# A change to a kernel

A Trainium2 kernel in raw Bass. Each change is traced through the code before it is run; then its result is given, and at the end why.

## The inputs

From the reference program:

~~~python
D_MODEL = 1024
BATCH = 1
SEQ = 256
DEPTH = 1
MLA_HEADS = 8
MLA_Q_RANK = 384
MLA_KV_RANK = 256
MLA_NOPE = 64
MLA_ROPE = 32
MLA_V = 64
ROPE_BASE = 10000.0
DIFF_HEADS = 4
DIFF_D = 64
IN_SPLITS = (MLA_Q_RANK, MLA_KV_RANK, MLA_ROPE,
             2 * DIFF_HEADS * DIFF_D, 2 * DIFF_HEADS * DIFF_D, DIFF_HEADS * 2 * DIFF_D)
IN_WIDTH = sum(IN_SPLITS)
IN_OFFSETS = tuple(int(v) for v in np.cumsum(IN_SPLITS)[:-1])
REL_BUCKETS = 32
REL_MAX_DIST = 128
MEM_LEN = 256
MEM_HEADS = 4
MEM_HEAD_DIM = D_MODEL // MEM_HEADS
D_FF = 2816
Q_BLOCK = 128
ALPHA = (2.0 * DEPTH) ** 0.25
BETA = (8.0 * DEPTH) ** -0.25
LN_EPS = 1e-5
RMS_EPS = 1e-6
DEPTH_2 = 2
HEAD_DIM = 64
N_HEADS = D_MODEL // HEAD_DIM
HEADS_A = (N_HEADS * 3) // 8
HEADS_B = N_HEADS // 4
HEADS_C = N_HEADS - HEADS_A - HEADS_B
D_A = HEADS_A * HEAD_DIM
D_B = HEADS_B * HEAD_DIM
D_C = HEADS_C * HEAD_DIM
D_MIX = D_A + D_B + D_C
D_PROJ = 2 * D_A + 2 * D_B + 3 * D_C
CONV_A_WIDTH = 31
CONV_C_WIDTH = 3
def setup_inputs(seed=0):
    out = dict(first_inputs(seed))
    for name, value in second_inputs(seed + 1).items():
        if name != "x":
            out[name + "_2"] = value
    for name, value in third_inputs(seed + 2).items():
        if name != "x":
            out[name + "_3"] = value
    return out
def setup_inputs(seed=0):
    import zlib
    import numpy as np
    out = dict(_drawn_inputs(seed))
    spreads = {}
    factors = {'q_norm_g': 8.0,
     'kv_norm_g': 8.0,
     'lam_q1': 3.017,
     'lam_k1': 4.56,
     'lam_q2': 2.973,
     'lam_k2': 4.108,
     'diff_norm_g': 3.338,
     'b_gate': 4.084,
     'norm1_g_3': 8.0,
     'q_norm_g_3': 8.0,
     'k_norm_g_3': 8.0,
     'conv_b_3': 8.0,
     'd_skip_3': 200.0,
     'ssd_norm_g_3': 8.0,
     'norm2_g_3': 8.0,
     'w_peer_q_3': 3.755,
     'peer_keys1_3': 3.769,
     'peer_keys2_3': 3.819,
     'peer_u_3': 4.098,
     'peer_v_3': 3.735}
    for name, (base, spread) in spreads.items():
        noise = np.random.default_rng([zlib.crc32(name.encode()), seed]).standard_normal(out[name].shape)
        drawn = base * np.exp(spread * noise) if base else spread * noise
        out[name] = __import__('jax').numpy.asarray(drawn.astype(out[name].dtype))
    for name, factor in factors.items():
        out[name] = (out[name] * factor).astype(out[name].dtype)
    return out
~~~

## The kernel

This version passes the check below. Parts that the changes do not touch are left out, as marked.

~~~python
import math
from contextlib import ExitStack
import numpy as np
import concourse.bass as bass
from concourse import mybir
from concourse.alu_op_type import AluOpType as ALU
F32 = mybir.dt.float32
F32R = mybir.dt.float32r
U32 = mybir.dt.uint32
ACT = mybir.ActivationFunctionType
AX = mybir.AxisListType
P = 128
D = 1024
SEQ = 256
NT = SEQ // P
KD = D // P
# ... lines 17 to 39 left out
    def __init__(self, kind, slot, tile, cols, ends, split, widths=(), nk=0):
        self.kind, self.slot, self.tile, self.cols, self.split = kind, slot, tile, cols, split
# ... lines 42 to 46 left out
def plan():
    stages = {}
    slot = tile = 0
    def add(name, kind, cols, ends, split, **more):
        nonlocal slot, tile
        stages[name] = Stage(kind, slot, tile, cols, ends, split, **more)
        slot, tile = slot + len(cols), tile + len(ends)
    def tok(name, nk, widths, split=True):
# ... lines 55 to 61 left out
    def rows(name, nk, split=False):
        add(name, "rows", [SLOT] * nk, [nk, nk], split)
    def feat(name, ntile, split=True):
# ... lines 65 to 95 left out
    rows("ssdo", INNER // P, True)
# ... lines 97 to 147 left out
def pack_stream(x):
# ... lines 149 to 151 left out
        slot, c0 = s.slot, 0
# ... lines 153 to 206 left out
    s = STAGES["ssdo"]
# ... lines 208 to 288 left out
def build(nc, wstream, rows, mixrow, cols, diag, consts, relb, keys, x_tok, xT_in, memT_in, ws, out, tbuf):
    ctx = ExitStack()
    with ctx:
# ... lines 292 to 294 left out
        def S(name):
            if name not in sems:
                sems[name] = ctx.enter_context(nc.semaphore(name))
            return sems[name]
# ... lines 299 to 301 left out
        xpair = sb("xpair", [P, 2, KD, SEQ], F32R)
# ... lines 303 to 342 left out
        def weights(pe, s, turn=0):
            split, o = ORDER[s]
            if split:
                pe.wait_ge(S("w_lo"), o + 1 + LOOP * turn)
                return wpair[:, 0, o % PAIRS], wpair[:, 1, o % PAIRS]
            pe.wait_ge(S(f"loaded{s % RING}"), 16 * (s // RING + 1))
            return (ring[:, s % RING],)
        class Splitter:
# ... lines 351 to 370 left out
            def cover(self, name, n=-1, more=2):
                st = STAGES[name]
                if st.split:
                    end = min(st.ends[n] + more, RUN_END[st.slot])
                    self.to(ORDER[end - 1][1] + 1)
# ... lines 376 to 379 left out
        def products(pe, out_, a, b, start, stop_, signal=None):
            terms = [(0, 0), (0, 1), (1, 0)] if len(a) == 2 else [(0, 0)]
            for n, (i, j) in enumerate(terms):
                last = n == len(terms) - 1
                mm = pe.matmul(out_, a[i], b[j], start=start and n == 0, stop=stop_ and last)
                if last and signal is not None:
                    mm.then_inc(S(signal), 1)
                else:
                    release(mm)
        def part(w, c):
            return [a[:, c] for a in w]
        def bank(g, t):
            return psum[:, 2 * (g % 2) + t, :]
        held = []
        def hold(slot):
            held.append(slot)
# ... lines 396 to 422 left out
        QORDER += [("norm1", 4), ("qk3", 8), ("oa3", 4), ("xs", 8), ("y3", 8), ("mix3", 4), ("norm2", 4),
# ... lines 424 to 430 left out
        def pe_tok(pe, name, src, ns=range(8)):
            s = STAGES[name]
            slot = ([s.slot] + s.ends)[ns[0]]
            for n, w in enumerate(s.widths):
                if n not in ns:
                    continue
# ... lines 437 to 440 left out
                for k0 in range(0, s.nk, kper):
                    ks = range(k0, min(k0 + kper, s.nk))
                    ws_ = weights(pe, slot)
                    for k in ks:
                        x_part(pe, k)
                    for t in range(NT):
                        for k in ks:
                            rhs = part(ws_, slice((k - k0) * w, (k - k0 + 1) * w))
                            end = k == s.nk - 1
                            products(pe, bank(g, t)[:, 0:w], src(k, t), rhs, k == 0, end,
                                     f"lin_done{t}" if end else None)
                    hold(slot)
                    slot += 1
        def pe_tok_piece(pe, name, src, i):
# ... lines 455 to 461 left out
            ws_ = weights(pe, s.slot + i)
            ks = range(j * kper, (j + 1) * kper)
            for t in range(NT):
                for k in ks:
                    end = k == s.nk - 1
                    products(pe, piece_bank(t), src(k, t), part(ws_, slice((k - ks[0]) * HALF, (k - ks[0] + 1) * HALF)),
                             k == 0, end, f"lin_done{t}" if end else None)
            hold(s.slot + i)
        def piece_bank(t):
            return psum[:, 2 + t, :]
        def pe_feat(pe, name, src, after=None, middle=None):
            s = STAGES[name]
            for n in range(s.ntile):
# ... lines 475 to 477 left out
                for t in range(2):
                    for j in range(2):
                        slot = s.slot + 4 * n + 2 * t + j
                        w = weights(pe, slot)
                        for k in range(KD):
                            x_part(pe, k)
                            products(pe, bank(g, t)[:, j * SEQ:(j + 1) * SEQ], part(w, slice(k * P, (k + 1) * P)),
                                     [x_[:, k, :] for x_ in src], k == 0, k == KD - 1,
                                     f"lin_done{t}" if j == 1 and k == KD - 1 else None)
                        hold(slot)
# ... lines 488 to 491 left out
        def pe_transpose(pe, name, srcs, ready=None):
            for i, group in enumerate(srcs):
                if ready is not None and i % ready[2] == 0:
                    pe.wait_ge(S(ready[0]), ready[1] + i // ready[2] + 1)
                q = Q[name] + i
                if q >= 2:
                    pe.wait_ge(S(f"tr_out{q % 2}"), q // 2)
                for j, src in enumerate(group):
                    r = src.shape[-1]
                    mm = pe.transpose(psum[0:r, 6 + q % 2, j * P:(j + 1) * P], src, ident)
                    if j == 0 and len(group) > 1:
                        release(mm)
                mm.then_inc(S("tr_done"), 1)
# ... lines 505 to 511 left out
        def pairs(src, n=KD):
            return [[src[:, t, c * P:(c + 1) * P] for c in range(c0, min(c0 + 2, n)) for t in range(NT)]
                    for c0 in range(0, n, 2)]
# ... lines 515 to 525 left out
        X_ORDER = ["ffn0", "ln1", "o", "mix", "ln2", "memo", "ln3", "n1_0", "mix_0", "n2_0", "n1_1", "mix_1", "n2_1", "norm1",
                   "mix3", "norm2"]
        def quarter(i):
            return slice(4 * (i % 2), 4 * (i % 2) + 4), tt(i // 2)
# ... lines 530 to 533 left out
        def x_block(name, i, a):
            if name in NORMS:
                f, t = quarter(i)
                return xpair[:, a, f, t], psum[:, quarter_bank(name, i), :].rearrange("p (c s) -> p c s", c=4)
            return xpair[:, a, 2 * i:2 * i + 2, :], psum[:, 6 + (Q[name] + i) % 2, :].rearrange("p (c s) -> p c s", c=2)
# ... lines 539 to 568 left out
        def pe_ffn(pe, name):
            s = STAGES[name]
            n, f0 = NF, FT0[name]
            def up(f, i=0):
# ... lines 573 to 575 left out
                for j in range(2):
                    slot = s.slot + up_slot(f) + j
                    w = weights(pe, slot, i)
                    for k in range(KD):
                        x_part(pe, k)
                        products(pe, b[:, j * SEQ:(j + 1) * SEQ], part(w, slice(k * P, (k + 1) * P)),
                                 [xpair[:, a, k, :] for a in (0, 1)], k == 0, k == KD - 1,
                                 "hid_done" if j == 1 and k == KD - 1 else None)
                    hold(slot)
            def down(f, i=0):
                slot = s.slot + down_slot(f)
                w = weights(pe, slot, i)
# ... lines 588 to 590 left out
                for nn in range(2):
                    for t in range(NT):
                        products(pe, bank(s.tile + nn, t), [hpair[:, a, (f0 + f) % 2, tt(t)] for a in (0, 1)],
                                 part(w, slice(nn * HALF, (nn + 1) * HALF)), f == 0, False,
                                 "down_done" if nn + t == 2 else None)
                hold(slot)
# ... lines 597 to 611 left out
        def pe_last_downs(pe, s, h, slots):
            ws_ = []
            for t, nn, j in ((0, 0, 0), (0, 1, 0), (0, 0, 1), (0, 1, 1), (1, 0, 0), (1, 0, 1), (1, 1, 0), (1, 1, 1)):
                if (t, nn) == (0, 0):
                    ws_.append(weights(pe, slots[j]))
                    pe.wait_ge(S("hid_out"), h + j + 1)
                products(pe, bank(s.tile + nn, t), [hpair[:, a, (h + j) % 2, tt(t)] for a in (0, 1)],
                         part(ws_[j], slice(nn * HALF, (nn + 1) * HALF)), False, j == 1,
                         f"lin_done{t}" if j == 1 else None)
            for slot in slots:
                hold(slot)
        H0 = FT0["peer"]
        D0 = H0 - 2 * (H0 // NF)
        def pe_peer_up(pe, f, i=0, step=0, ks=range(KD)):
            s = STAGES["peer"]
            slot = s.slot + peer_up(f)
            if ks[0] == 0:
                pe.wait_ge(S("hid_act"), H0 + f - 1 + step * i)
                weights(pe, slot, i)
            w = [wpair[:, a, ORDER[slot][1] % PAIRS] for a in (0, 1)]
            for k in ks:
                x_part(pe, k)
                products(pe, psum[:, 4 + f % 2, 0:SEQ], part(w, slice(k * P, (k + 1) * P)),
                         [xpair[:, a, k, :] for a in (0, 1)], k == 0, k == KD - 1,
                         "hid_done" if k == KD - 1 else None)
            if ks[-1] == KD - 1:
                hold(slot)
        def pe_peer_down(pe, h, f, i=0, step=0):
            s = STAGES["peer"]
            slot = s.slot + peer_down(f)
            w = weights(pe, slot, i)
            pe.wait_ge(S("hid_out"), H0 + h + 1 + step * i)
            for nn in range(2):
                for t in range(NT):
                    products(pe, bank(s.tile + nn, t), [hpair[:, a, h % 2, tt(t)] for a in (0, 1)],
                             part(w, slice(nn * HALF, (nn + 1) * HALF)), h == 0, False,
                             "down_done" if nn + t == 2 else None)
            hold(slot)
# ... lines 650 to 675 left out
        def loop_tiles(eng, split, name, step):
# ... lines 677 to 694 left out
            split.cover(name, more=1)
# ... lines 696 to 829 left out
        def halves(h):
            return slice(h * HALF, (h + 1) * HALF)
        class Rows:
            def __init__(self, dve, chain, stage, scale):
                self.dve, self.chain, self.s, self.scale = dve, chain, STAGES[stage], scale
            def add(self, t, h):
                r = res[:, t, halves(h)]
                self.dve.wait_ge(S(f"lin_done{t}"), self.s.tile + h + 1)
                self.dve.scalar_tensor_tensor(out=r, in0=bank(self.s.tile + h, t), scalar=self.scale, in1=r, op0=ALU.mult,
# ... lines 839 to 841 left out
            def stats(self, t, h):
                self.added(t, h)
                self.chain.mark(self.dve.bn_stats(bst[:, t, 6 * h:6 * h + 6], res[:, t, halves(h)]))
# ... lines 845 to 851 left out
            def rms(self, name, t, h, dst):
                self.dve.scalar_tensor_tensor(out=dst[:, t, halves(h)], in0=res[:, t, halves(h)],
                                              scalar=rstd[:, t:t + 1], in1=row_of(name)[:, halves(h)], op0=ALU.mult,
                                              op1=ALU.mult).then_inc(S("normed"), 1)
            def layer(self, name, t, h):
                r, row = res[:, t, halves(h)], row_of(name)
                self.chain(self.dve.scalar_tensor_tensor(out=r, in0=r, scalar=mv[:, t, 0:1], in1=row[:, halves(h)],
                                                         op0=ALU.subtract, op1=ALU.mult))
                self.dve.scalar_tensor_tensor(out=r, in0=r, scalar=rstd[:, t:t + 1], in1=row[:, D:][:, halves(h)],
# ... lines 861 to 863 left out
            def row_used(self, name):
                self.normed(name, 1)
                self.dve.nop().then_inc(S("row_used"), 1)
# ... lines 867 to 907 left out
        def act_sqrt(act, name):
            i = NORMS.index(name)
            act.activation(spare, eps_col, ACT.Sqrt)
            for t in range(NT):
                one = slice(t, t + 1)
                if name in LAYER:
                    act.wait_ge(S("norm_ms"), 2 * LAYER.index(name) + t + 1)
                    act.activation(sd[:, one], ms[:, one], ACT.Sqrt).then_inc(S("norm_sd"), 1)
                    continue
                for h in range(2):
# ... lines 918 to 921 left out
                    act.activation(hn[:, t, halves(h)], res[:, t, halves(h)], ACT.Square,
# ... lines 923 to 1111 left out
        mix3 = region(23552, NT, 1024)
# ... lines 1113 to 1126 left out
        def y_pair(i, a):
            return xpair[:, a, 2 * (i % 4):2 * (i % 4) + 2, :]
        def y_bank(i):
            return psum[:, 6 + (Q["y3"] + i) % 2, :].rearrange("p (c s) -> p c s", c=2)
        ssdo_at = ORDER[STAGES["ssdo"].slot][1]
# ... lines 1132 to 1172 left out
        def tt(t):
            return slice(t * P, (t + 1) * P)
# ... lines 1175 to 1187 left out
        MLA = Attn("mla", two, 8, True, lambda h, t: [qT[0:96, h, tt(t)]], lambda h: [kT[0:96, h, :]],
                   lambda h, k: vm[:, k, h, :], MLA_V, bias_mla)
        DIFF = Attn("diff", two, 8, True, lambda h, t: [qkdT[d_at(h)[0], d_at(h)[1], tt(t)]],
                    lambda h: [qkdT[d_at(h)[0], 4 + d_at(h)[1], :]], lambda h, k: vd[:, k, h // 2, :], P, bias_diff)
        MEM = Attn("mem", two, 4, False, lambda h, t: [mqT[:, 2 * h + c, tt(t)] for c in range(2)],
                   lambda h: [mkT[:, 2 * h + c, :] for c in range(2)],
                   lambda h, k: mvv[:, k, h * 256:(h + 1) * 256], 256, None, 256 ** -0.5)
        MOBA = Attn("moba", moba_pair, 16, True, lambda h, t: [q3T[m_at(h), h // 2, tt(t)]],
# ... lines 1196 to 1287 left out
        def _(pe):
            X = [xpair[:, a] for a in (0, 1)]
            def xt(k, t):
                return [x_[:, k, tt(t)] for x_ in X]
            def of(b, c0=0):
                return lambda k, t: [b[:, c0 + k, tt(t)]]
# ... lines 1294 to 1305 left out
            pe_transpose(pe, "cq", [[cq[:, t, c * P:(c + 1) * P] for c in (0, 1) for t in range(NT)],
# ... lines 1307 to 1312 left out
            for name, src in (("q", qm), ("k", km)):
                pe_transpose(pe, name, [[src[:, t, h, :] for h in (2 * i, 2 * i + 1) for t in range(NT)]
# ... lines 1315 to 1321 left out
            pe_transpose(pe, "o", pairs(om))
# ... lines 1323 to 1326 left out
            pe_transpose(pe, "mix", pairs(mix))
# ... lines 1328 to 1338 left out
            pe_transpose(pe, "memo", pairs(mo))
# ... lines 1340 to 1344 left out
            for l in range(2):
# ... lines 1346 to 1379 left out
                pe_transpose(pe, f"catb_{l}", [[cat[:, t, c * P:(c + 1) * P] for c in (3, 4) for t in range(NT)]])
# ... lines 1381 to 1383 left out
                def wout(js):
                    ws_ = {j: weights(pe, st_out.slot + j)[0] for j in js}
                    for t in range(NT):
                        for n in range(2):
                            for j in js:
                                mm = pe.matmul(bank(st_out.tile + n, t), catT[:, WOUT_K[j], tt(t)],
                                               ws_[j][:, n * HALF:(n + 1) * HALF], start=(j == 0), stop=(j == KD - 1))
                                if j == KD - 1:
                                    mm.then_inc(S(f"lin_done{t}"), 1)
                                else:
                                    release(mm)
                    for j in js:
                        hold(st_out.slot + j)
# ... lines 1397 to 1399 left out
                for t in range(NT):
                    for f in range(3):
                        mm = pe.matmul(psum[:, 4 + t, f * P:(f + 1) * P], cacc[:, f, tt(t)], ident, start=False,
# ... lines 1403 to 1407 left out
                pe_transpose(pe, f"cata_{l}", [[cat[:, t, c * P:(c + 1) * P] for c in (0, 1) for t in range(NT)],
# ... lines 1409 to 1419 left out
            pe_transpose(pe, "qk3", pairs(qkv, 16), ("qk_normed", 0, 2))
# ... lines 1421 to 1424 left out
            pe_transpose(pe, "oa3", pairs(oa))
# ... lines 1426 to 1429 left out
            def xs_groups(n):
                if 2 <= n <= 5:
                    m = n - 2
                    pe.wait_ge(S("silu3"), m + 1)
                    for i in range(2):
# ... lines 1435 to 1437 left out
                        for j in range(4):
                            mm = pe.transpose(psum[:, 6 + q % 2, j * P:(j + 1) * P],
                                              cvb[:, m % 2, 2 * i + j % 2, tt(j // 2)], ident)
# ... lines 1441 to 1449 left out
            pe.matmul(psum[:, 4, 32:64], uto[:, P:2 * P], a_tok[:, 0:32], start=True, stop=False)
            pe.matmul(psum[:, 4, 32:64], ut, a_tok[:, 32:64], start=False, stop=True).then_inc(S("acum"), 1)
            pe_tok(pe, "gssd", xt, (0,))
            pe.wait_ge(S("acum_out"), 1)
            wait_lin(pe, STAGES["gssd"].tile)
            wait_tr(pe, Q["y3"])
            pe.wait_ge(S("silu3"), 8)
            for i in range(SSD_H + 2):
                if i < SSD_H:
                    g = i // 4
                    if i % 4 == 0:
                        if g >= 2:
                            pe.wait_ge(S("cb_out"), g - 1)
                        pe.matmul(psum[:, 6 + g % 2, 0:256], bT[:, g, 0:P], cT[:, g, :], start=True, stop=True)
                        pe.matmul(psum[:, 6 + g % 2, 256:384], bT[:, g, P:2 * P], cT[:, g, P:2 * P], start=True,
                                  stop=True).then_inc(S("cb_done"), 1)
                    if i >= 2:
                        pe.wait_ge(S("seg"), i - 1)
                    b = psum[:, 4 + i % 2, :]
                    pe.matmul(b[:, 0:256], a_tok[:, i:i + 1].to_broadcast([P, P]), uto[:, 0:256], start=True, stop=False)
                    pe.matmul(b[:, P:256], a_tok[:, 32 + i:33 + i].to_broadcast([P, P]), ut, start=False,
                              stop=True).then_inc(S("rowsum"), 1)
                h = i - 2
                if h >= 0:
                    g, m = h // 4, mbuf[:, h % 2, :]
                    pe.wait_ge(S("mready"), h + 1)
                    if h % 4 == 0 and g >= 2:
                        pe.wait_ge(S("yout"), g - 1)
                    o = psum[:, 2 + g % 2, :]
                    c = (h % 4) * 64
                    pe.matmul(o[:, c:c + 64], m[:, 0:P], xs[:, 0, h * 64:(h + 1) * 64], start=True, stop=True)
                    pe.matmul(o[:, 256 + c:256 + c + 64], m[:, P:2 * P], xs[:, 0, h * 64:(h + 1) * 64], start=True,
                              stop=False)
                    pe.matmul(o[:, 256 + c:256 + c + 64], m[:, 2 * P:3 * P], xs[:, 1, h * 64:(h + 1) * 64], start=False,
                              stop=True).then_inc(S("ydone"), 1)
            pe.wait_ge(S("yout"), SSD_G)
            pe_tok(pe, "gssd", xt, (1,))
            def y_group(i):
                q = Q["y3"] + i
                if i % 2 == 0:
                    pe.wait_ge(S("y_normed"), i // 2 + 1)
                if q >= 2:
                    pe.wait_ge(S(f"tr_out{q % 2}"), q // 2)
                for j in range(4):
                    c = 2 * i + j // 2
                    mm = pe.transpose(psum[:, 6 + q % 2, j * P:(j + 1) * P], y3[:, j % 2, c * P:(c + 1) * P], ident)
                    if j == 0:
                        release(mm)
                mm.then_inc(S("tr_done"), 1)
            for i in range(4):
                y_group(i)
            s = STAGES["ssdo"]
            wait_lin(pe, s.tile)
            for k in range(16):
# ... lines 1504 to 1519 stand in the diff
            x_comes("norm2")
            def scores(n):
                if n == 0:
                    pe.wait_ge(S("c_keys"), 16)
                    return
                wait_lin(pe, STAGES["pq"].tile + n)
                for i in (2 * n - 2, 2 * n - 1):
                    if i >= 2:
                        pe.wait_ge(S(f"ps_out{i % 2}"), i // 2)
                    for t in range(NT):
                        for j in range(2):
                            c = 2 * i + j
                            mm = pe.matmul(psum[:, 6 + i % 2, t * 256 + j * P:t * 256 + (j + 1) * P],
                                           pqT[:, c, tt(t)], kbuf[:, c, :], start=True, stop=True)
                            if t + j == 0:
                                release(mm)
                    mm.then_inc(S("ps_done"), 1)
            pe_feat(pe, "pq", X, scores)
            scores(4)
            for f in range(NA):
                pe_peer_up(pe, f)
            pe.wait_ge(S("selected"), 1)
            pe_transpose(pe, "peer", [[sel[:, a, t, :] for a in (0, 1) for t in range(NT)],
                                      [sel[:, 2, t, :] for t in range(NT)]])
            wait_lin(pe, STAGES["peer"].tile)
            for n in range(SEQ // 4):
                pe.wait_ge(S("oh_ready"), n + 1)
                pe.wait_ge(S("oh_act"), n + 1)
                pe.wait_ge(S("oh_pool"), n + 1)
                if n >= 4:
                    pe.wait_ge(S("w_out"), n - 3)
                for j in range(4):
                    mm = pe.matmul(psum[:, n % 4, j * P:(j + 1) * P], oh1[:, n % 2, j, :],
                                   oh2[:, n % 2, j, :].bitcast(F32), start=True, stop=True)
                    if j == 0:
                        release(mm)
                mm.then_inc(S("w_done"), 1)
                if n // 5 < NB:
                    pe_peer_up(pe, NA + n // 5, ks=((0, 1), (2, 3), (4, 5), (6,), (7,))[n % 5])
            pe.wait_ge(S("w_out"), SEQ // 4)
            pe_peer(pe)
        @block.scalar
        def _(act):
            copy = act.copy
            chain = Chain(act, "act_step")
            split = Splitter(act, high=True)
            def lin(name, t, put):
                s = STAGES[name]
                for n in range(s.ntile):
                    split.cover(name, n)
                    act.wait_ge(S(f"lin_done{t}"), s.tile + n + 1)
                    put(n, bank(s.tile + n, t)).then_inc(S(f"lin_out{t}"), 1)
            def tr(name, n, dst):
                out_transpose(act, copy, 0, name, n, dst)
            for i in range(4):
                act.dma_start(x32[:, 2 * i:2 * i + 2, :], xT_in[:, 2 * i:2 * i + 2, :]).then_inc(S(f"x_in{i}"), 16)
            for i in range(4):
# ... lines 1577 to 1580 left out
                copy(xpair[:, 0, 2 * i:2 * i + 2, :], x32[:, 2 * i:2 * i + 2, :]).then_inc(S("x_hi"), 1)
# ... lines 1582 to 1592 left out
            split.cover("gate")
# ... lines 1594 to 1607 left out
            act.nop().then_inc(S("gate_ready"), 1)
# ... lines 1609 to 1616 left out
            split.cover("upm")
            split.cover("upd")
            act_x(act, "mix")
            split.cover("wo")
# ... lines 1621 to 1628 left out
            split.cover("memo", more=1)
# ... lines 1630 to 1633 left out
            for l in range(2):
# ... lines 1635 to 1640 left out
                split.cover(f"cina{l}", 0)
                act.wait_ge(S("lin_done0"), s.tile + 1)
                copy(pf[:, 0:2, :].rearrange("p c s -> p (c s)"), bank(s.tile, 0)).then_inc(S("lin_out0"), 1)
                split.cover(f"cina{l}", more=0)
                act.wait_ge(S("lin_done0"), s.tile + 2)
                copy(pf[:, 4:6, :].rearrange("p c s -> p (c s)"), bank(s.tile + 1, 0)).then_inc(S("lin_out0"), 1)
# ... lines 1647 to 1650 left out
                split.cover(f"bin{l}")
                for t in range(NT):
                    act.wait_ge(S(f"lin_done{t}"), s.tile + 1)
                    act.activation(buv[:, t, :], bank(s.tile, t), ACT.Gelu_apprx_tanh).then_inc(S(f"lin_out{t}"), 1)
# ... lines 1655 to 1672 left out
            for n in range(s.ntile):
                split.cover("qkv", n)
                c = slice(n * HALF, (n + 1) * HALF)
                act.wait_ge(S("lin_done0"), s.tile + n + 1)
                copy(qkv[:, 0, c], bank(s.tile + n, 0)).then_inc(S("lin_out0"), 1)
# ... lines 1678 to 1681 left out
            def gates(name, ns=(0, 1)):
                s = STAGES[name]
                for n in ns:
                    split.cover(name, n)
                    for t in range(NT):
                        act.wait_ge(S(f"lin_done{t}"), s.tile + n + 1)
                        if t == 1 and n == 0:
                            act.wait_ge(S("lin_out1"), s.tile)
                        act.activation(g3[:, t, n * HALF:(n + 1) * HALF], bank(s.tile + n, t),
# ... lines 1691 to 1713 left out
            split.cover("dt")
# ... lines 1715 to 1717 left out
            act.wait_ge(S("dt_one"), 1)
            act.activation(tiny[:, 6, :], tiny[:, 4, :], ACT.Ln).then_inc(S("dt_ln"), 1)
            s = STAGES["xbc"]
            for n in range(s.ntile + 1):
                if n < s.ntile:
                    split.cover("xbc", n)
                    if 2 <= n < 6:
                        xs_out(act, copy, n - 2, 0)
                    act.wait_ge(S("lin_done0"), s.tile + n + 1)
                    if n >= 2:
                        act.wait_ge(S("conv3"), n - 1)
                    else:
                        act.wait_ge(S("pads"), 1)
                    copy(cbuf[:, n % 2, 0:2, 3:259], bank(s.tile + n, 0).rearrange("p (c s) -> p c s", s=SEQ))\
                        .then_inc(S("lin_out0"), 1)
                    split.step()
                m = n - 1
                if m >= 0:
                    act.wait_ge(S("conv3"), m + 1)
                    dst = cvb[:, m % 2] if m < 4 else (bT if m < 6 else cT)[:, 4 * (m % 2):4 * (m % 2) + 4, :]
                    act.activation(dst, cvb[:, m % 2], ACT.Silu).then_inc(S("silu3"), 1)
                if n < s.ntile:
                    if 2 <= n < 6:
                        act.wait_ge(S("tr_done"), Q["xs"] + 2 * (n - 1))
                    if n >= 2:
                        act.wait_ge(S("silu3"), n - 1)
                    wait_lin(act, s.tile + n + 1)
                    for f in range(4):
                        ft = 4 * n + f
                        act.activation(cvb[:, n % 2, f, :], cbuf[:, n % 2, f, 0:SEQ], ACT.Identity,
                                       scale=pcol[:, PC_CONV3 + ft * 4:PC_CONV3 + ft * 4 + 1],
                                       bias=pcol[:, PC_CONV3B + ft:PC_CONV3B + ft + 1]).then_inc(S("tap3"), 1)
                    split.step()
            gates("gssd", (0,))
            def squares(g, t):
                act.wait_ge(S("y_gated"), NT * g + t + 1)
                act.activation(xs[:, t, g * 256:(g + 1) * 256], y3[:, t, g * 256:(g + 1) * 256], ACT.Square,
                               accum_out=gst[:, 8 * t + g:8 * t + g + 1]).then_inc(S("y_sq"), 1)
            for h in range(SSD_H):
                act.wait_ge(S("seg"), h + 1)
                act.activation(ebuf[:, h % 2, :], ebuf[:, h % 2, :], ACT.Exp).then_inc(S("sexp"), 1)
                if h >= 10 and h % 4 in (2, 3):
                    squares((h - 10) // 4, h % 4 - 2)
            for g in range((SSD_H - 10) // 4 + 1, SSD_G):
                for t in range(NT):
                    squares(g, t)
            split.step()
            act.wait_ge(S("y_ms"), 1)
            act.activation(grs, gst, ACT.Sqrt).then_inc(S("y_sd"), 1)
            gates("gssd", (1,))
            for i in range(8):
                if i >= 4:
                    split.to(ssdo_at + 2 * (i - 4) + 4)
                act.wait_ge(S("tr_done"), Q["y3"] + i + 1)
                if i >= 4:
                    act.wait_ge(S("w_used"), ssdo_at + 2 * (i - 4) + 2)
                copy(y_pair(i, 0), y_bank(i)).then_inc(S("y_hi"), 1)
            split.cover("ssdo")
            split.begin("wo3")
            act_x(act, "mix3")
            split.cover("wo3", more=1)
            act_sqrt(act, "norm2")
            act_x(act, "norm2")
            s = STAGES["pq"]
            for n in range(5):
                if n < 4:
                    split.cover("pq", n)
                    act.wait_ge(S("lin_done0"), s.tile + n + 1)
                    copy(pqT[:, 4 * n:4 * n + 2, :].rearrange("p c s -> p (c s)"), bank(s.tile + n, 0))\
                        .then_inc(S("lin_out0"), 1)
                if n > 0:
                    i = 2 * n - 2
                    act.wait_ge(S("ps_done"), i + 1)
                    copy(sc3[:, :, 2 * i:2 * i + 2, :].rearrange("p t c k -> p t (c k)"),
                         psum[:, 6, :].rearrange("p (t c) -> p t c", t=2)).then_inc(S("ps_out0"), 1)
            o = ORDER[STAGES["peer"].slot][1]
            def early(f):
                act.wait_ge(S("hid_done"), H0 + f + 1)
                to = ga[:, f, :] if f < NA else gb[:, f - NA, :]
                act.activation(to, psum[:, 4 + f % 2, 0:SEQ], ACT.Gelu).then_inc(S("hid_act"), 1)
            split.to(o + 3)
            for f in range(NA):
                early(f)
                split.to(o + min(f + 4, NA + 2))
                if f == 17:
                    act.wait_ge(S("top_shift"), 1)
                    act.activation(cv[:, :, :, :].rearrange("p t h k -> p (t h k)"),
                                   cv[:, :, :, :].rearrange("p t h k -> p (t h k)"), ACT.Exp).then_inc(S("top_exp"), 1)
            tr("peer", 2, lambda i, b: (selT[:, 2 * i:2 * i + 2 - i, :],
                                        b[:, 0:512 - 256 * i].rearrange("p (c s) -> p c s", s=SEQ)))
            def onehot(n):
                if n >= 2:
                    act.wait_ge(S("w_done"), n - 1)
                    act.wait_ge(S("oh_act"), n)
                tok = n * 4 + 3
                act.activation(ohd, iota, ACT.Abs, bias=selT[:, 1, tok:tok + 1], scale=-1.0).then_inc(S("oh_dist"), 1)
                act.wait_ge(S("oh_dist"), n + 1)
                act.activation(oh2[:, n % 2, 3, :], ohd, ACT.Relu, bias=ut[:, P - 1:P], scale=-1.0)\
                   .then_inc(S("oh_act"), 1)
            wait_tr(act, Q["peer"] + 2)
            onehot(0)
            act.wait_ge(S("oh_act"), 1)
            onehot(1)
            for n in range(SEQ // 4):
                act.wait_ge(S("w_mul"), n + 1)
                act.copy(wexp[:, 4 * n:4 * n + 4, :], psum[:, n % 4, :].rearrange("p (s e) -> p s e", s=4)[:, :, NA:])\
                   .then_inc(S("w_out"), 1)
                if n + 2 < SEQ // 4:
                    onehot(n + 2)
                if n % 5 == 1 and n > 5:
                    early(NA + n // 5 - 1)
                if n % 5 == 2 and n // 5 < NB:
                    split.to(o + NA + 3 + n // 5)
            act_peer(act, split)
        @block.vector
        def _(dve):
# ... lines 1834 to 1836 left out
            def lin(name, t, put):
                s = STAGES[name]
                for n in range(s.ntile):
                    split.cover(name, n)
                    dve.wait_ge(S(f"lin_done{t}"), s.tile + n + 1)
                    put(n, bank(s.tile + n, t)).then_inc(S(f"lin_out{t}"), 1)
            def tr(name, n, dst):
                out_transpose(dve, copy, 1, name, n, dst)
            def finish():
                chain.wait()
                dve.nop().then_inc(S("final_ready"), 1)
            chain(dve.memset(eps_col, RMS_EPS))
            for i in range(4):
                split.to(i)
                dve.wait_ge(S("x_hi"), i + 1)
                dve.tensor_tensor(xpair[:, 1, 2 * i:2 * i + 2, :], x32[:, 2 * i:2 * i + 2, :],
                                  xpair[:, 0, 2 * i:2 * i + 2, :].bitcast(F32), ALU.subtract).then_inc(S("x0_lo"), 1)
# ... lines 1854 to 1870 left out
            dve.nop().then_inc(S("lam_sum"), 1)
# ... lines 1872 to 1895 left out
            dve.nop().then_inc(S("c_normed"), 1)
            wait_row(dve, "bgate")
            s = STAGES["gate"]
            for n in range(4):
                split.cover("gate", n)
                for t in range(NT):
                    dve.wait_ge(S(f"lin_done{t}"), s.tile + n + 1)
                    dve.tensor_tensor(gate[:, t, n * HALF:(n + 1) * HALF], bank(s.tile + n, t),
                                      row_of("bgate")[:, n * HALF:(n + 1) * HALF], ALU.add).then_inc(S(f"lin_out{t}"), 1)
            wait_lin(dve, s.tile + 4)
            dve.nop().then_inc(S("gate_sum"), 1)
            dve.nop().then_inc(S("row_used"), 1)
# ... lines 1908 to 1931 left out
            dve.nop().then_inc(S("roped"), 1)
# ... lines 1933 to 1961 left out
            dve.nop().then_inc(S("od_ms"), 1)
# ... lines 1963 to 1970 left out
            dve.nop().then_inc(S("om_ready"), 1)
            dve_x(dve, "o")
            dve.wait_ge(S("gate_ready"), 1)
            for name in ("upm", "upd"):
                s = STAGES[name]
                for n in range(2):
                    split.cover(name, n)
                    for t in range(NT):
                        c = slice(n * HALF, (n + 1) * HALF)
                        dve.wait_ge(S(f"lin_done{t}"), s.tile + n + 1)
                        if name == "upm":
                            dve.tensor_tensor(mix[:, t, c], bank(s.tile + n, t), gate[:, t, c], ALU.mult)\
                               .then_inc(S(f"lin_out{t}"), 1)
                        else:
                            g = gate[:, t, D + n * HALF:D + (n + 1) * HALF]
                            dve.tensor_tensor(g, bank(s.tile + n, t), g, ALU.mult).then_inc(S(f"lin_out{t}"), 1)
                            dve.wait_ge(S(f"lin_out{t}"), s.tile + n + 1)
                            chain(dve.tensor_tensor(mix[:, t, c], mix[:, t, c], g, ALU.add))
            dve.nop().then_inc(S("mixed"), 1)
            dve_x(dve, "mix")
            split.cover("wo")
# ... lines 1992 to 2001 left out
            dve.nop().then_inc(S("mo_ready"), 1)
            dve_x(dve, "memo")
            split.cover("memo", more=1)
# ... lines 2005 to 2007 left out
            dve.nop().then_inc(S("ws_free"), 1)
# ... lines 2009 to 2036 left out
            for l in range(2):
# ... lines 2038 to 2045 left out
                split.cover(f"cina{l}", 0)
                dve.wait_ge(S("lin_done1"), s.tile + 1)
                copy(pf[:, 2:4, :].rearrange("p c s -> p (c s)"), bank(s.tile, 1)).then_inc(S("lin_out1"), 1)
                split.cover(f"cina{l}", more=0)
# ... lines 2050 to 2059 left out
                def layer_stats(src, cols, sig):
# ... lines 2061 to 2067 left out
                    dve.nop().then_inc(S(sig), 1)
# ... lines 2069 to 2084 left out
                copy(pf[:, 6:8, :].rearrange("p c s -> p (c s)"), bank(s.tile + 1, 1)).then_inc(S("lin_out1"), 1)
# ... lines 2086 to 2094 left out
                dve.nop().then_inc(S("v_normed"), 1)
# ... lines 2096 to 2100 left out
                copy(pf[:, 10:12, :].rearrange("p c s -> p (c s)"), bank(s.tile, 1)).then_inc(S("lin_out1"), 1)
# ... lines 2102 to 2105 left out
                copy(pf[:, 14:16, :].rearrange("p c s -> p (c s)"), bank(s.tile + 1, 1)).then_inc(S("lin_out1"), 1)
# ... lines 2107 to 2109 left out
                dve.nop().then_inc(S("c_pad"), 1)
# ... lines 2111 to 2121 left out
                dve.nop().then_inc(S(f"tr_out{q % 2}"), 1)
                dve.nop().then_inc(S("b_mixed"), 1)
# ... lines 2124 to 2128 left out
                dve.nop().then_inc(S("c_ready"), 1)
# ... lines 2130 to 2133 left out
                dve.nop().then_inc(S("conv_a"), 1)
# ... lines 2135 to 2137 left out
                dve.nop().then_inc(S("row_used"), 1)
                dve.nop().then_inc(S("a_normed"), 1)
                if l == 0:
                    dve.nop().then_inc(S("ws_free"), 1)
# ... lines 2142 to 2168 left out
            dve.nop().then_inc(S("row_used"), 1)
            s = STAGES["qkv"]
            for n in range(s.ntile):
                split.cover("qkv", n)
                dve.wait_ge(S("lin_done1"), s.tile + n + 1)
                copy(qkv[:, 1, n * HALF:(n + 1) * HALF], bank(s.tile + n, 1)).then_inc(S("lin_out1"), 1)
# ... lines 2175 to 2184 left out
            dve.nop().then_inc(S("qk_ms"), 1)
# ... lines 2186 to 2188 left out
            for b in range(4):
# ... lines 2190 to 2203 left out
                dve.nop().then_inc(S("qk_normed"), 1)
            split.cover("gatt")
# ... lines 2206 to 2224 left out
            dve.nop().then_inc(S("moba_done"), 1)
            tr("oa3", 4, into(oaT))
            s = STAGES["atto"]
            for n in range(2):
                for t in range(NT):
                    c = slice(n * HALF, (n + 1) * HALF)
                    dve.wait_ge(S(f"lin_done{t}"), s.tile + n + 1)
                    dve.tensor_tensor(mix3[:, t, c], bank(s.tile + n, t), g3[:, t, c], ALU.mult)\
                       .then_inc(S(f"lin_out{t}"), 1)
            split.begin("dt")
            split.cover("dt")
            T = lambda i: tiny[:, i, :]
            s = STAGES["dt"]
            for t in range(NT):
                dve.wait_ge(S(f"lin_done{t}"), s.tile + 1)
                dve.tensor_tensor(T(0)[:, 32 * t:32 * t + 32], bank(s.tile, t)[:, 0:32], hrow[:, 128:160], ALU.add)\
# ... lines 2241 to 2245 left out
            dve.nop().then_inc(S("dt_arg"), 1)
            chain.mark(dve.memset(cbuf[:, 0, :, 0:3], 0.0))
            chain(dve.memset(cbuf[:, 1, :, 0:3], 0.0))
            dve.nop().then_inc(S("pads"), 1)
            dve.wait_ge(S("dt_exp"), 2)
            chain(dve.tensor_scalar(T(4), T(3), 1.0, None, ALU.add))
            dve.nop().then_inc(S("dt_one"), 1)
# ... lines 2253 to 2266 left out
            dve.nop().then_inc(S("steps"), 1)
# ... lines 2268 to 2276 left out
            for n in range(s.ntile):
                split.cover("xbc", n)
# ... lines 2279 to 2283 left out
                copy(cbuf[:, n % 2, 2:4, 3:259], bank(s.tile + n, 1).rearrange("p (c s) -> p c s", s=SEQ))\
# ... lines 2285 to 2301 left out
                dve.nop().then_inc(S("conv3"), 1)
# ... lines 2303 to 2305 left out
            split.cover("gssd", 0)
# ... lines 2307 to 2321 left out
                h = i - 1
                if 0 <= h < SSD_H:
                    g = h // 4
                    dve.wait_ge(S("sexp"), h + 1)
                    dve.wait_ge(S("cb_out"), g + 1)
                    if h >= 2:
                        dve.wait_ge(S("ydone"), h - 1)
                    m, e, c = mbuf[:, h % 2, :], ebuf[:, h % 2, :], cbt[:, g % 2, :]
                    chain.mark(dve.scalar_tensor_tensor(out=m[:, 0:256], in0=e[:, 0:256], scalar=T(9)[:, h:h + 1],
                                                        in1=c[:, 0:256], op0=ALU.mult, op1=ALU.mult))
                    dve.scalar_tensor_tensor(out=m[:, 256:384], in0=e[:, 256:384], scalar=T(9)[:, 32 + h:33 + h],
                                             in1=c[:, 256:384], op0=ALU.mult, op1=ALU.mult).then_inc(S("mready"), 1)
                    dve.wait_ge(S("mready"), h + 1)
                h = i - 4
                if h >= 0 and h % 4 == 3:
                    g = h // 4
                    dve.wait_ge(S("ydone"), h + 1)
                    yg = y3[:, :, g * 256:(g + 1) * 256]
                    dve.tensor_tensor(yg, yg, psum[:, 2 + g % 2, :].rearrange("p (t c) -> p t c", t=2), ALU.add)\
                       .then_inc(S("yout"), 1)
                h = i - 6
                if h >= 0 and h % 4 == 3:
                    g = h // 4
                    dve.wait_ge(S("yout"), g + 1)
                    for t in range(NT):
                        yg = y3[:, t, g * 256:(g + 1) * 256]
                        dve.tensor_tensor(yg, yg, zz(t, g // 2)[:, g % 2 * 256:(g % 2 + 1) * 256], ALU.mult)\
                           .then_inc(S("y_gated"), 1)
            split.step()
            dve.wait_ge(S("y_sq"), NT * SSD_G)
            chain(dve.tensor_scalar(gst, gst, 1.0 / 256, RMS_EPS, ALU.mult, ALU.add))
            dve.nop().then_inc(S("y_ms"), 1)
            dve.wait_ge(S("y_sd"), 1)
            chain(dve.reciprocal(gst, grs))
            wait_row(dve, "ssdn")
            gate_end = ORDER[STAGES["gssd"].slot + STAGES["gssd"].nslot - 1][1] + 1
            for b in range(4):
                c = slice(b * HALF, (b + 1) * HALF)
                for t in range(NT):
                    yt = y3[:, t, c].rearrange("p (g d) -> p g d", g=2)
                    chain.mark(dve.tensor_tensor(yt, yt, gst[:, 8 * t + 2 * b:8 * t + 2 * b + 2].unsqueeze(2)
                                                 .to_broadcast([P, 2, 256]), ALU.mult))
                chain.wait()
                for t in range(NT):
                    chain.mark(dve.tensor_tensor(y3[:, t, c], y3[:, t, c], row_of("ssdn")[:, c], ALU.mult))
                    if split.at < gate_end:
                        split.step()
                chain.wait()
                dve.nop().then_inc(S("y_normed"), 1)
            dve.nop().then_inc(S("row_used"), 1)
            split.cover("gssd")
            for i in range(8):
                if i >= 4:
                    split.to(ssdo_at + 2 * (i - 4) + 4)
                dve.wait_ge(S("y_hi"), i + 1)
                dve.tensor_tensor(y_pair(i, 1), y_bank(i), y_pair(i, 0).bitcast(F32), ALU.subtract)\
                   .then_inc(S(f"tr_out{(Q['y3'] + i) % 2}"), 1)
            split.cover("ssdo")
            s = STAGES["ssdo"]
            for n in range(2):
                for t in range(NT):
                    c = slice(n * HALF, (n + 1) * HALF)
                    dve.wait_ge(S(f"lin_done{t}"), s.tile + n + 1)
                    dve.tensor_tensor(g3[:, t, c], bank(s.tile + n, t), g3[:, t, c], ALU.mult)\
# ... lines 2386 to 2392 stand in the diff
            dve_rms(dve, Rows(dve, chain, "wo3", 1.0), "norm2", False)
            def top16(units, between=lambda: None):
                for v, ix, a, b in units:
                    chain.mark(dve.max(v[:, 0:8], a))
                chain.wait()
                between()
                for v, ix, a, b in units:
                    chain.mark(dve.match_replace(b, v[:, 0:8], a, -3.0e38))
                    chain.mark(dve.max_index(ix[:, 0:8].bitcast(U32), v[:, 0:8], a))
                chain.wait()
                between()
                for v, ix, a, b in units:
                    chain.mark(dve.max(v[:, 8:16], b))
                chain.wait()
                between()
                for v, ix, a, b in units:
                    chain.mark(dve.max_index(ix[:, 8:16].bitcast(U32), v[:, 8:16], b))
                chain.wait()
                between()
            s = STAGES["pq"]
            end = ORDER[s.slot + s.nslot - 1][1] + 1
            def next_split():
                if split.at < end:
                    split.step()
            for n in range(5):
                if n < 4:
                    split.cover("pq", n, more=2 if n < 3 else 0)
                    dve.wait_ge(S("lin_done1"), s.tile + n + 1)
                    copy(pqT[:, 4 * n + 2:4 * n + 4, :].rearrange("p c s -> p (c s)"), bank(s.tile + n, 1))\
                        .then_inc(S("lin_out1"), 1)
                if n > 0:
                    i = 2 * n - 1
                    dve.wait_ge(S("ps_done"), i + 1)
                    copy(sc3[:, :, 2 * i:2 * i + 2, :].rearrange("p t c k -> p t (c k)"),
                         psum[:, 7, :].rearrange("p (t c) -> p t c", t=2)).then_inc(S("ps_out1"), 1)
                    dve.wait_ge(S("ps_out0"), n)
                    dve.wait_ge(S("ps_out1"), n)
                    top16([(v16[:, t, j], i16[:, t, j], sc3[:, t, j], sc3b[:, t, j])
                           for t in range(NT) for j in range(4 * n - 4, 4 * n)], next_split)
            chain.mark(copy(i16f[:, :, :, :].rearrange("p t c k -> p (t c k)"),
                            i16[:, :, :, :].rearrange("p t c k -> p (t c k)").bitcast(U32)))
            wait_lin(dve, s.tile + 4)
            chain(copy(v16p.rearrange("p t c k -> p (t c k)"), v16[:, :, :, :].rearrange("p t c k -> p (t c k)")))
            for t in range(NT):
                v = v16[:, t].rearrange("p (h b) k -> p h b k", b=2)
                vp = v16p[:, t].rearrange("p (h b) k -> p h b k", b=2)
                for a0, na, nb, off in ((0, 1, 16, 0), (1, 3, 8, 16), (4, 4, 4, 40), (8, 8, 1, 56)):
                    chain.mark(dve.tensor_tensor(
                        cand[:, t, :, off:off + na * nb].rearrange("p h (a b) -> p h a b", a=na),
                        vp[:, :, 0, a0:a0 + na].unsqueeze(3).to_broadcast([P, 8, na, nb]),
                        v[:, :, 1, 0:nb].unsqueeze(2).to_broadcast([P, 8, na, nb]), ALU.add))
            chain.wait()
            top16([(cv[:, t, h], ci[:, t, h], cand[:, t, h], candb[:, t, h]) for t in range(NT) for h in range(8)])
            def flat(a):
# ... lines 2447 to 2457 left out
            dve.nop().then_inc(S("top_shift"), 1)
# ... lines 2459 to 2488 left out
            dve.nop().then_inc(S("selected"), 1)
# ... lines 2490 to 2553 left out
~~~

## The check

Each version is built for the chip and then run in the instruction-level simulator with its race detector on. The run must end, and the outputs must be finite and agree with the reference within bounds. A version can fail by a data race, a semaphore race, a deadlock, NaN or inf, wrong values, a read of memory that it has not written, or a refusal by the build. The simulator fills memory that was never written with NaN and refuses most reads of bytes that still belong to an earlier tile.

## Change 1, to the kernel above

~~~diff
--- before.py
+++ after.py
@@ -1504,16 +1504,25 @@
                 if k % 2 == 0:
                     q = Q["y3"] + k // 2
                     pe.wait_ge(S(f"tr_out{q % 2}"), q // 2 + 1)
+                if k >= 14:
+                    continue
                 w = weights(pe, s.slot + k)
                 for nn in range(2):
                     for t in range(NT):
                         products(pe, bank(s.tile + nn, t), [xpair[:, a, k % 8, tt(t)] for a in (0, 1)],
-                                 part(w, halves(nn)), k == 0, k == 15, f"lin_done{t}" if k == 15 else None)
+                                 part(w, halves(nn)), k == 0, False)
                 hold(s.slot + k)
                 if k % 2 == 1 and k < 8:
                     y_group(4 + k // 2)
-            pe.wait_ge(S("mix3"), 1)
-            pe_transpose(pe, "mix3", pairs(mix3))
+            w = [weights(pe, s.slot + k) for k in (14, 15)]
+            for nn in range(2):
+                for t in range(NT):
+                    for j in range(2):
+                        products(pe, bank(s.tile + nn, t), [xpair[:, a, 6 + j, tt(t)] for a in (0, 1)],
+                                 part(w[j], halves(nn)), False, j == 1, f"lin_done{t}" if j == 1 else None)
+            for k in (14, 15):
+                hold(s.slot + k)
+            pe_transpose(pe, "mix3", pairs(mix3), ("mix3", 0, 2))
             x_comes("mix3")
             pe_tok(pe, "wo3", xt)
             pe_norm(pe, "norm2", hn)
@@ -2386,7 +2395,7 @@
                        .then_inc(S(f"lin_out{t}"), 1)
                     dve.wait_ge(S(f"lin_out{t}"), s.tile + n + 1)
                     chain(dve.tensor_tensor(mix3[:, t, c], mix3[:, t, c], g3[:, t, c], ALU.add))
-            dve.nop().then_inc(S("mix3"), 1)
+                dve.nop().then_inc(S("mix3"), 1)
             split.begin("wo3")
             dve_x(dve, "mix3")
             split.cover("wo3", more=1)
~~~

### Trace

1. Hunks, in order.
(a) PE, ssdo loop: k = 14 and 15 keep the `tr_out` wait, then `continue`. k = 0..13 run with `stop=False` and no signal.
(b) PE tail: takes `weights` of slots 14 and 15 together, multiplies by bank with j inside, signals `lin_done{t}` at j = 1, then holds both slots.
(c) PE: `pe.wait_ge(S("mix3"), 1)` becomes `ready=("mix3", 0, 2)`.
(d) DVE: the `mix3` nop moves inside `for n`.
Touched: banks `bank(s.tile + nn, t)`, xpair columns 6 and 7, wpair, `lin_done0/1`, `mix3`, and through `hold`/`release` the count `w_used`.

2. Do the sums stay the same? The old k = 14 used xpair column 14 % 8 = 6, and k = 15 used 7. The tail uses `6 + j`, with w[0] for slot 14 and w[1] for slot 15. `start` is True only at k = 0 and the tail passes False, so no tail matmul clears bits. Each of the four banks gets 16 contributions. The arithmetic is unchanged.

3. Is xpair ready for the tail? At k = 14, q = Q["y3"] + 7, and the wait on `tr_out{q%2}` for `q // 2 + 1` comes before `continue`. That increment is on the DVE low-half write of pair 7, which itself waited `y_hi` >= 8. Pair 7 is columns 6 and 7. The wait survives the edit, which closes this.

4. Signals: (nn,t) = (0,0) gives `lin_done0` = s.tile+1, (0,1) gives `lin_done1` = s.tile+1, and nn = 1 brings both to s.tile+2. DVE waits `s.tile + n + 1`. While DVE reads bank(s.tile,0), PE writes bank(s.tile,1) and then the banks of s.tile+1. By `2 * (g % 2) + t` those are different banks. Matmuls complete in program order on TensorE, as the Trainium skill's tensor engine page states, so the signal on a bank's last matmul covers its sum. No collision.

5. `mix3`: `pairs(mix3)` has four groups, c0 = 0, 2, 4, 6. i = 0 waits for 1 and reads columns 0..255; i = 1 reads 256..511; i = 2 waits for 2 and reads from 512; i = 3 reads the rest. DVE increments after both t of n = 0 (columns 0..511), then after n = 1. The nop follows `chain(...)`, whose one-call form is used for dependent DVE operations; its body is left out. Only DVE raises `mix3`, to 1 and then 2. Halves and counts match.

6. Now the weight pairs. `weights` waits `w_lo >= o + 1` and uses `o % PAIRS`. The value of PAIRS is not printed. Can it be bounded? If 2, splitting order index o+NA+2 needs slot o+NA released. ACT does that split at n = 2 of the one-hot loop (`split.to(o + NA + 3 + n // 5)`). That slot is held by PE at n = 4 and released by the first matmul of n = 5, which needs `oh_act` >= 6. ACT has given only 5 by then. So 2 would hang the passing code and PAIRS is at least 3. The opening DVE loop `split.to(i)` reaches 3 pairs, and ACT's `split.to(o + 3)` before `early(0)` also fits 3 exactly.

7. First stall question: the tail waits for slot 15 before any matmul releases slot 13. With three pairs, index 15 reuses the pair of slot 12. Slot 12 was held at the end of k = 12 and released by the first matmul of k = 13. ACT and DVE can therefore fill 14 and 15 during `split.cover("ssdo")`. The tail starts.

8. Second stall question: what else does `split.cover("ssdo")` fill? `cover` has `more=2` and goes to `min(s.ends[n] + more, RUN_END[st.slot])`. With ssdo of 16 slots that is indices 0..17 relative to ssdo_at, if the run goes on into wo3. Stage wo3 is multiplied with pair source `xt`, so its weights are split, and PE uses it directly after ssdo. RUN_END's lines are left out; a run of consecutive split stages would carry on through it. The later `split.begin("wo3")` leaves some doubt, its body being unseen.

9. Walk of indices 16 and 17 with three pairs. Index 16 reuses slot 13's pair. `hold(13)` is released by the first non-signalling matmul of the tail, so it proceeds. Index 17 reuses slot 14's pair. Before the change, `hold(14)` came after k = 14 and the first matmul of k = 15 released it. Now `hold` for 14 and 15 comes only after every tail product. The next `release` is at j == 0 of the first mix3 transpose, behind `pe.wait_ge(S("mix3"), 1)`.

10. Who raises `mix3`? DVE, after its gated additions, which follow `split.cover("ssdo")` in DVE program order. That cover must finish index 17's low half, which needs the ACT high half, which needs slot 14 used. ACT is in its own `split.cover("ssdo")` and raises nothing else. PE waits for mix3, DVE waits for the split of 17, and the split waits for the release of 14: a cycle. The `lin_done` signals are already posted, but DVE does not reach their waits.

11. Cross-check with another place that holds two slots at the end: `pe_last_downs` takes both slots and holds them after its products, and `loop_tiles` calls `split.cover(name, more=1)`. With more = 1 the furthest index reuses the third slot from the end, already released. That fits three pairs and shows the limit the ssdo cover exceeds by one. With four pairs, index 17 would need only slot 13 and the cycle would vanish.

12. Remaining places: the transposes write banks 6 and 7 behind `tr_out`, apart from banks 0..3, so an early group 0 beside DVE's n = 1 reads does not collide. The early mix3 transposes lead to writes of xpair by `act_x`/`dve_x`. Those wait on transposes that PE issued after the tail matmuls, so columns 6 and 7 were read first.

13. Weighing: values, banks, `lin_done` and the split `mix3` wait all close. The remaining fault is the late release of slot 14 against a cover reaching two slots beyond ssdo. It would occur on every schedule if PAIRS is 3 and the run includes wo3. Both are supported by the printed lines but not printed outright. The forecast is a deadlock at the end of ssdo. If RUN_END stops at ssdo, or PAIRS is larger, the version would pass, its riskiest access being the early transpose of mix3, closed by the per-half increment.

Verdict before the run: it deadlocks (chance of passing: 39 in 100).

### Result

The version deadlocked.

~~~text
DeadlockException: Deadlock detected!
simulate(): machine quiescent with 9 timeline(s) still parked — deadlock:
  Core 0: DVE waits for ACT, ACT waits for PE, PE waits for DVE.
  The program has branches, so an instruction said to be still to come may never run.
  Core 0: DVE is stuck at I-21503 (TensorTensor, kernel.py:365): w_hi (Sem135) is 609 and must be >= 610. ACT I-16492 (TensorCopy, kernel.py:362) would add 1, but ACT is stuck at it; 122 more instructions would add to it.
  Core 0: ACT is stuck at I-16492 (TensorCopy, kernel.py:362): w_used (Sem141) is 606 and must be >= 607. PE I-10677 (Matmult, kernel.py:501) would add 1, but comes 1 instruction after I-10676, where PE is stuck; 111 more instructions would add to it.
  Core 0: PE is stuck at I-10676 (EventSemaphore, just before kernel.py:501): mix3 (Sem182) is 0 and must be >= 1. DVE I-21514 (EventSemaphore, just before kernel.py:2394) would add 1, but comes 6 instructions after I-21503, where DVE is stuck; 1 more instruction would add to it.
  Core 0: PL is stuck at I-634 (EventSemaphore, just before kernel.py:365): w_lo (Sem105) is 609 and must be >= 632. DVE I-21503 (TensorTensor, kernel.py:365) would add 1, but DVE is stuck at it; 122 more instructions would add to it.
  Core 0: SP is stuck at I-23390 (FusedRegOps, just before kernel.py:1207): w_lo (Sem105) is 609 and must
~~~

## Trying a fix

Steps 9 and 10 found this ring. ACT's wait for `w_used` 607 at 606 and DVE's for `w_hi` 610 are index 609, `ssdo_at` + 17, with PAIRS 3; PE is parked on `mix3` 0. The repair must release slot 14 before that wait.

~~~diff
--- before.py
+++ after.py
@@ -1521,6 +1521,6 @@
                         products(pe, bank(s.tile + nn, t), [xpair[:, a, 6 + j, tt(t)] for a in (0, 1)],
                                  part(w[j], halves(nn)), False, j == 1, f"lin_done{t}" if j == 1 else None)
-            for k in (14, 15):
-                hold(s.slot + k)
+                        if nn + t == 2:
+                            hold(s.slot + 14 + j)
             pe_transpose(pe, "mix3", pairs(mix3), ("mix3", 0, 2))
             x_comes("mix3")
~~~

Slot 14 is held after its last product, in bank (1, 1), and the first of the three matmuls of j = 1 releases it. `w_used` reaches 607 without `mix3`, so both covers end. Slot 15 is still released by the first mix3 transpose, as in the passing kernel. The remaining risk is the early transposes, hidden until now, and the left-out body of `release`; both look sound. Chance of passing: 90 in 100.

The patched version passed the check.

The run confirms that releasing slot 14 inside the tail ends the ring; the patched version was not run on a chip. It cures the fault, gives up nothing of the change, and adds no wait. The cause's "must release slot 14 before that wait" is too strong: `split.cover("ssdo", more=1)` on ACT and DVE is another place the code shows, since it would stop before the pair of slot 14 is needed. The body of `split.begin` is left out. The forecast guessed at the left-out body of `release`. No run tested the per-half `mix3` wait alone.

## Why change 1 failed

A weight pair is refilled only after its slot's release, so an engine may not wait, still owing a release, for one that must first finish a split needing it. The rule comes from the message, where ACT is stuck on `w_used`; the body of `Splitter` is left out. Before the change, slot 14 was held after k = 14 and the first product of k = 15 released it. These are real semaphore waits, so a chip would hang too (not run).

The trace in hindsight. The forecast was right; steps 9 and 10 decided it. One detail of step 1 is loose, without effect on the forecast: the `tr_out` wait stands under `if k % 2 == 0`, so k = 14 keeps it and k = 15 never had it.

The result settles three doubts: PAIRS is 3 (609 − 607 + 1), the run reaches past ssdo into wo3, and the cover goes two slots on. Step 6 had argued only for "at least 3". Step 8 rested on the left-out RUN_END lines, step 5 on the left-out chain body, and all the release reasoning on the unprinted body of `release`. The patched version passed with the merged tail and the per-half `mix3` kept, which bears out the closing of values, banks and signals in steps 2 to 5.

To carry over. When a change merges the last slots of a split stage and moves their `hold` past all the products, compare the splitters' look-ahead with the slots already released before the next PE wait. A wait on an engine that must first finish that look-ahead closes a cycle when the look-ahead needs a slot whose release comes only after the wait.
